# A change to a kernel

A Trainium2 kernel in Tile for eight cores. Each change is traced through the code before it is run; then its result is given, and at the end why.

## The inputs

From the reference program:

~~~python
D_MODEL = 1024
BATCH = 1
SEQ = 2048
DEPTH = 1
N_Q_HEADS = 16
N_KV_HEADS = 2
HEAD_DIM = 64
Q_GROUP = N_Q_HEADS // N_KV_HEADS
ATTN_WIDTH = N_Q_HEADS * HEAD_DIM
KV_WIDTH = N_KV_HEADS * HEAD_DIM
WINDOW = 128
BLOCK = 128
NEG_INF = -1e30
NUM_BUCKETS = 32
MAX_DISTANCE = 128
POOL_WINDOWS = (2, 4, 8, 16)
N_POOL_GROUPS = 4
POOL_WIDTH = D_MODEL
POOL_GROUP_WIDTH = POOL_WIDTH // N_POOL_GROUPS
DEEPNORM_ALPHA = (2 * DEPTH) ** 0.25
DEEPNORM_BETA = (8 * DEPTH) ** -0.25
LN_EPS = 1e-5
SPLITS = (ATTN_WIDTH, KV_WIDTH, KV_WIDTH, ATTN_WIDTH, POOL_WIDTH, POOL_WIDTH, D_MODEL, D_MODEL)
IN_WIDTH = sum(SPLITS)
kernel_name = "hybrid_swa_sink_pool_deepnorm_adaln"
_drawn_inputs = setup_float32
def setup_float32(seed: int = 0) -> dict:
    key = jax.random.key(0)
    ks = jax.random.split(key, 16)
    f32 = jnp.float32
    n = lambda k, shape: jax.random.normal(k, shape, f32)
    return {
        "x": n(ks[0], (BATCH, SEQ, D_MODEL)),
        "c": n(ks[1], (BATCH, D_MODEL)),
        "rel_bias": 0.5 * n(ks[2], (NUM_BUCKETS, N_Q_HEADS)),
        "w_ada": 0.1 * D_MODEL ** -0.5 * n(ks[3], (DEPTH, D_MODEL, 3 * D_MODEL)),
        "b_ada": 0.01 * n(ks[4], (DEPTH, 3 * D_MODEL)),
        "w_in": D_MODEL ** -0.5 * n(ks[5], (DEPTH, D_MODEL, IN_WIDTH)),
        "sinks": n(ks[6], (DEPTH, N_Q_HEADS)),
        "w_pool_mix": POOL_GROUP_WIDTH ** -0.5 * n(ks[7], (DEPTH, N_POOL_GROUPS, POOL_GROUP_WIDTH, POOL_GROUP_WIDTH)),
        "pool_scale": 1.0 + 0.1 * n(ks[8], (DEPTH, POOL_WIDTH)),
        "w_attn_proj": DEEPNORM_BETA * ATTN_WIDTH ** -0.5 * n(ks[9], (DEPTH, ATTN_WIDTH, D_MODEL)),
        "w_pool_proj": DEEPNORM_BETA * POOL_WIDTH ** -0.5 * n(ks[10], (DEPTH, POOL_WIDTH, D_MODEL)),
        "w_out": DEEPNORM_BETA * D_MODEL ** -0.5 * n(ks[11], (DEPTH, D_MODEL, D_MODEL)),
        "ln_gain": 1.0 + 0.02 * n(ks[12], (DEPTH, D_MODEL)),
        "ln_bias": 0.02 * n(ks[13], (DEPTH, D_MODEL)),
    }
def setup_float32(seed=0):
    import zlib
    import numpy as np
    out = dict(_drawn_inputs(seed))
    spreads = {}
    factors = {'c': 4.439,
     'rel_bias': 8.0,
     'w_ada': 4.447,
     'b_ada': 8.0,
     'sinks': 8.0,
     'pool_scale': 7.063,
     'w_attn_proj': 3.191,
     'ln_gain': 2.89,
     'ln_bias': 2.747}
    for name, (base, spread) in spreads.items():
        noise = np.random.default_rng([zlib.crc32(name.encode()), seed]).standard_normal(out[name].shape)
        drawn = base * np.exp(spread * noise) if base else spread * noise
        out[name] = __import__('jax').numpy.asarray(drawn.astype(out[name].dtype))
    for name, factor in factors.items():
        out[name] = (out[name] * factor).astype(out[name].dtype)
    return out
def setup_inputs():
    return {k: jnp.asarray(v).astype(jnp.bfloat16) for k, v in setup_float32(0).items()}
~~~

## The kernel

This version passes the check below.

~~~python
import math
import ml_dtypes
import numpy as np
from concourse import bass, mybir
from concourse.libnrt import (
    PhysicalAddress,
    get_dma_mask_from_physical,
    logical_to_physical_core_id,
)
F32 = mybir.dt.float32
BF16 = mybir.dt.bfloat16
U16 = mybir.dt.uint16
ACT = mybir.ActivationFunctionType
ALU = mybir.AluOpType
D = 1024
KC = 8
H = 16
ALPHA = 2.0 ** 0.25
EPS = 1e-5
BIG = 1e30
NWIN = 11
PIECES = ((0, 64), (64, 64), (128, 64), (192, 32), (224, 32))
NP = len(PIECES)
class InOrder:
    def __init__(self, tc, engine):
        self._tc = tc
        self._engine = engine
    def __getattr__(self, name):
        call = getattr(self._engine, name)
        def issue(*args, **kwargs):
            return self._tc.keep_in_program_order(call(*args, **kwargs))
        return issue
WINDOWS = (2, 4, 8, 16)
AXES = ("core_a", "core_b", "hbm")
def input_shard_spec():
    return {
        "w_ada": (None, None, AXES),
        "b_ada": (None, AXES),
    }
def _bucket(dist):
    d = np.maximum(dist, 1).astype(np.float32)
    large = 16 + (np.log(d / np.float32(16)) / np.float32(math.log(128 / 16)) * np.float32(16)).astype(np.int32)
    large = np.minimum(large, 31)
    return np.where(dist < 16, dist, large)
def _constants():
    m = np.arange(256)
    onehot = -(np.arange(32)[:, None] == _bucket(m % 128)[None, :]).astype(np.float32)
    i = np.arange(128)
    upper = (i[None, :] > i[:, None]).astype(np.float32)
    consts = np.zeros((128, 128 * 4), np.float32)
    half = 0.5 * (i[:, None] % 64 == i[None, :] % 64)
    quart = 0.25 * (i[:, None] % 32 == i[None, :] % 32)
    pairs = np.concatenate([half, half * np.where(i[:, None] < 64, 1.0, -1.0), quart], axis=1).astype(np.float32)
    consts[:, 0:128] = np.eye(128)
    consts[:, 128:256] = upper
    consts[:, 256:384] = upper.T
    consts[:, 384:512] = 1.0 - upper.T
    perpid = np.zeros((8, 66), np.float32)
    for p in range(8):
        for g, w in enumerate(WINDOWS):
            t = np.arange(16)
            perpid[p, g * 16:(g + 1) * 16] = w / np.minimum(t + 1, w) if p == 0 else 1.0
        perpid[p, 64] = 0.0 if p == 0 else 1.0
        perpid[p, 65] = BIG if p == 0 else 0.0
    return (
        onehot.astype(ml_dtypes.bfloat16),
        consts.astype(ml_dtypes.bfloat16),
        upper.astype(np.uint16),
        perpid,
        pairs,
    )
def kernel(tc, ins, outs):
    nc = tc.nc
    pe, act, dve, pool, sp = (InOrder(tc, e) for e in (nc.tensor, nc.scalar, nc.vector, nc.gpsimd, nc.sync))
    out = outs[0]
    x, c, rel_bias = ins["x"], ins["c"], ins["rel_bias"]
    w_in = ins["w_in"][0]
    onehot_np, consts_np, upper_np, perpid_np, pairs_np = _constants()
    onehot_d = nc.inline_tensor(onehot_np, name="k_onehot")
    consts_d = nc.inline_tensor(consts_np, name="k_consts")
    upper_d = nc.inline_tensor(upper_np, name="k_upper")
    perpid_d = nc.inline_tensor(perpid_np, name="k_perpid")
    pairs_d = nc.inline_tensor(pairs_np, name="k_pairs")
    import contextlib
    es = contextlib.ExitStack()
    with es:
        sb = es.enter_context(tc.sbuf_pool(name="sb", bufs=1))
        ps = es.enter_context(tc.psum_pool(name="ps", bufs=1))
        def T(shape, dt, name, **kw):
            return sb.tile(shape, dt, name=name, **kw)
        PO = tc.keep_in_program_order
        warm = T([1, 1], F32, "warm")
        nc.vector.memset(warm[:], 0.0)
        nc.scalar.activation(warm[:], warm[:], ACT.Tanh)
        c_sb = T([128, 8], BF16, "c_sb")
        nc.sync.dma_start(c_sb[:], c[0, :].rearrange("(p j) -> p j", j=8))
        wada = T([128, 8, 384], BF16, "wada", tag="tm")
        wada_v = ins["w_ada"][0].rearrange("(p j) n -> p j n", j=8)
        for i in range(2):
            nc.sync.dma_start(wada[:, 4 * i:4 * i + 4, :], wada_v[:, 4 * i:4 * i + 4, :])
        onehot = T([32, 256], BF16, "onehot")
        nc.scalar.dma_start(onehot[:], onehot_d[:, :])
        rb = T([32, H], BF16, "rb")
        nc.scalar.dma_start(rb[:], rel_bias[:, :])
        bada = T([128, 3], BF16, "bada")
        with nc.allow_non_contiguous_dma(reason="small vector"):
            nc.scalar.dma_start(bada[:], ins["b_ada"][0, :].rearrange("(f p) -> p f", p=128))
        consts = T([128, 4, 128], BF16, "consts")
        nc.scalar.dma_start(consts[:], consts_d[:, :].rearrange("p (a b) -> p a b", a=4))
        ident = consts[:, 0, :]
        mgt = consts[:, 1, :]
        mTp = consts[:, 2, :]
        mTc = consts[:, 3, :]
        pid = nc.sync.partition_id()
        xt = T([128, 3, D], BF16, "xt")
        x0 = x[0]
        nc.sync.dma_start(xt[:, 1:3, :], x0[bass.ds(pid * 256, 256), :].rearrange("(t p) d -> p t d", p=128))
        nc.sync.dma_start(xt[:, 0, :], x0[bass.ds(((pid * 2 + 15) % 16) * 128, 128), :])
        w_kv = T([128, 8, 256], BF16, "w_kv")
        perpid = T([128, 66], F32, "perpid")
        upper = T([128, 128], U16, "upper")
        sinks = T([128, H], BF16, "sinks")
        nc.scalar.dma_start(sinks[:], ins["sinks"][0:1, :].to_broadcast([128, H]))
        flag = perpid[:, 64:65]
        negflag = perpid[:, 65:66]
        def wtile(name):
            return sb.tile([128, 8, 512], BF16, name=name, tag="win", bufs=NWIN)
        class W:
            def __init__(self, name, src):
                v = src.rearrange("(k p) n -> p k n", p=128)
                self.v = v
                self.name = name
                self.h = []
            def load(self, i, pieces=1):
                t = wtile(self.name)
                self.h.append(t)
                n = 512 // pieces
                for q in range(pieces):
                    PO(nc.sync.dma_start(t[:, :, q * n:(q + 1) * n], self.v[:, :, i * 512 + q * n:i * 512 + (q + 1) * n]))
            def col(self, k, c0, n=128):
                return self.h[c0 // 512][:, k, c0 % 512:c0 % 512 + n]
        th_c = T([128, 8], F32, "th_c")
        silc = T([128, 8], F32, "silc")
        silb = T([128, 8], BF16, "silb")
        act.activation(th_c[:], c_sb[:], ACT.Tanh, scale=0.5)
        dve.scalar_tensor_tensor(silc[:], th_c[:], 1.0, c_sb[:], ALU.add, ALU.mult)
        dve.tensor_scalar(silb[:], silc[:], 0.5, None, ALU.mult)
        negb1 = T([128, H, 128], BF16, "negb1")
        def bias_block(jb):
            bp = ps.tile([128, 32, H], F32, name="bias_ps", tag="s", bufs=2)
            for jj in range(32):
                j = jb * 32 + jj
                pe.matmul(bp[:, jj, :], onehot[:, 128 - j:256 - j], rb[:], start=True, stop=True)
            return bp
        def bias_evac(jb, bp):
            src = bp[:].rearrange("p j h -> p h j")
            dst = negb1[:, :, jb * 32:(jb + 1) * 32]
            if jb:
                act.copy(dst, src)
            else:
                dve.tensor_copy(dst, src)
        bias_evac(0, bias_block(0))
        mod_ps = ps.tile([128, 3], F32, name="mod_ps", tag="g", bufs=3)
        for f in range(3):
            for j in range(8):
                pe.matmul(mod_ps[:, f:f + 1], wada[:, j, f * 128:(f + 1) * 128], silb[:, j:j + 1], start=(j == 0), stop=(j == 7))
        mine = T([128, 3], F32, "mine")
        dve.tensor_tensor(mine[:], mod_ps[:], bada[:], ALU.add)
        every = T([128, 8, 3], F32, "every")
        w_q = W("w_q", w_in[:, 0:1024])
        w_ag = W("w_ag", w_in[:, 1280:2304])
        w_pin = W("w_pin", w_in[:, 2304:3328])
        w_pg = W("w_pg", w_in[:, 3328:4352])
        w_ma = W("w_ma", w_in[:, 4352:5376])
        w_mp = W("w_mp", w_in[:, 5376:6400])
        w_ap = W("w_ap", ins["w_attn_proj"][0])
        w_pp = W("w_pp", ins["w_pool_proj"][0])
        w_out = W("w_out", ins["w_out"][0])
        with tc.collective(replica_groups=[list(range(8))], shared_outs=[every[:]], sems=1) as cc:
            (recv,) = cc.sems
            cc.remote_dma_broadcast_einops(every[:], mine[:], remote_sem=recv, repeat="R p f -> S p R f")
            PO(nc.gpsimd.tensor_copy(w_kv[:, 0, 0:1], mine[:, 0:1]))
            cc.wait_inc(recv, 16, acquire=[every[:]])
        nc.sync.dma_start(w_kv[:], w_in[:, 1024:1280].rearrange("(k p) n -> p k n", p=128))
        w_q.load(0, 2)
        PO(nc.sync.dma_start(perpid[:], perpid_d[bass.ds(pid, 1), :].to_broadcast([128, 66])))
        PO(nc.sync.dma_start(upper[:], upper_d[:, :]))
        w_q.load(1, 2)
        for wt in (w_ag, w_pin):
            wt.load(0)
            wt.load(1)
        wmix = T([128, 4, 2, 256], BF16, "wmix")
        sp.dma_start(wmix[:], ins["w_pool_mix"][0].rearrange("g (a p) n -> p g a n", p=128))
        pscale_b = T([128, 8], BF16, "pscale_b")
        with nc.allow_non_contiguous_dma(reason="small vector"):
            sp.dma_start(pscale_b[:], ins["pool_scale"][0, :].rearrange("(k p) -> p k", p=128))
        for wt in (w_pg, w_ma, w_mp):
            wt.load(0)
            wt.load(1)
        for i in range(2):
            w_ap.load(i)
            w_pp.load(i)
        gain = T([128, 512], BF16, "gain")
        lnb = T([128, 512], BF16, "lnb")
        for hf in range(2):
            hs = slice(hf * 512, (hf + 1) * 512)
            sp.dma_start(gain[hf * 64:(hf + 1) * 64, :], ins["ln_gain"][0:1, hs].to_broadcast([64, 512]))
            sp.dma_start(lnb[hf * 64:(hf + 1) * 64, :], ins["ln_bias"][0:1, hs].to_broadcast([64, 512]))
        gain4 = T([128, 256], BF16, "gain4")
        lnb4 = T([128, 256], BF16, "lnb4")
        for hf in range(4):
            hs = slice(hf * 256, (hf + 1) * 256)
            sp.dma_start(gain4[hf * 32:(hf + 1) * 32, :], ins["ln_gain"][0:1, hs].to_broadcast([32, 256]))
            sp.dma_start(lnb4[hf * 32:(hf + 1) * 32, :], ins["ln_bias"][0:1, hs].to_broadcast([32, 256]))
        pairs = T([128, 3, 128], F32, "pairs")
        sp.dma_start(pairs[:], pairs_d[:, :].rearrange("p (a b) -> p a b", a=3))
        w_out.load(0)
        w_out.load(1)
        ev = every[:].rearrange("p r f -> p (r f)")
        negsink = T([128, H], F32, "negsink")
        dve.tensor_scalar(negsink[:], sinks[:], -1.0, None, ALU.mult)
        bias_evac(1, bias_block(1))
        xT = T([128, KC, 384], BF16, "xT", tag="xp")
        for kp in range(4):
            pt = ps.tile([128, 2, 384], BF16, name="xT_ps", tag="s", bufs=2)
            for a in range(2):
                for t in (1, 2, 0):
                    pe.transpose(pt[:, a, t * 128:(t + 1) * 128], xt[:, t, (2 * kp + a) * 128:(2 * kp + a + 1) * 128], ident)
            if kp % 2:
                act.copy(xT[:, 2 * kp:2 * kp + 2, :], pt[:])
            else:
                dve.tensor_copy(xT[:, 2 * kp:2 * kp + 2, :], pt[:])
        b2 = bias_block(2)
        b3 = bias_block(3)
        kk = T([128, 2, 384], BF16, "kk")
        vv = T([128, 3, 128], BF16, "vv")
        ones = T([128, 128], BF16, "ones")
        pool.memset(ones[:], 1.0)
        scol = T([128, 8], F32, "scol")
        dve.tensor_scalar(scol[:], ev[:, 8:16], 1.0, None, ALU.add)
        uT = T([128, KC, 384], BF16, "uT")
        for k in range(KC):
            if k % 3 == 2:
                act.activation(uT[:, k, :], xT[:, k, :], ACT.Identity, bias=ev[:, k:k + 1], scale=scol[:, k:k + 1])
            else:
                dve.tensor_scalar(uT[:, k, :], xT[:, k, :], scol[:, k:k + 1], ev[:, k:k + 1], ALU.mult, ALU.add)
        k_ps = ps.tile([128, 384], F32, name="k_ps", tag="g", bufs=3)
        for k in range(KC):
            pe.matmul(k_ps[:], w_kv[:, k, 0:128], uT[:, k, :], start=(k == 0), stop=(k == 7))
        for g in range(2):
            act.copy(kk[0:64, g, :], k_ps[g * 64:(g + 1) * 64, :])
            dve.tensor_copy(kk[64:128, g, :], k_ps[g * 64:(g + 1) * 64, :])
        v_ps = ps.tile([128, 3, 128], F32, name="v_ps", tag="g", bufs=3)
        for t in range(3):
            for k in range(KC):
                pe.matmul(v_ps[:, t, :], uT[:, k, t * 128:(t + 1) * 128], w_kv[:, k, 128:256], start=(k == 0), stop=(k == 7))
        dve.tensor_scalar(vv[:], v_ps[:], 0.5, None, ALU.mult)
        bias_evac(2, b2)
        bias_evac(3, b3)
        negb0 = T([128, H, 128], BF16, "negb0")
        mfl = T([128, 128], BF16, "mfl")
        pool.tensor_scalar(mfl[:], mgt, negflag, None, ALU.mult)
        for hh in range(2):
            hs = slice(hh * 8, hh * 8 + 8)
            pool.tensor_tensor(negb0[:, hs, :], negb1[:, hs, :], mfl[:].unsqueeze(1).to_broadcast([128, 8, 128]), ALU.add)
        qT = T([128, 8, 256], BF16, "qT", tag="qy")
        sga = T([128, 8, 256], BF16, "sga")
        sgp = T([128, 8, 256], BF16, "sgp")
        tm = T([128, 8, 2, 256], F32, "tm")
        pin = T([128, 8, 272], BF16, "pin", tag="xp")
        pooled = T([128, 8, 256], BF16, "pooled")
        gaT = T([128, 8, 256], BF16, "gaT")
        gpT = T([128, 8, 256], BF16, "gpT")
        pscale = T([128, 8], F32, "pscale")
        def dense_mm(wt, cp):
            pt = ps.tile([128, 2, 256], F32, name="dense_ps", tag="g", bufs=3)
            for a in range(2):
                for k in range(KC):
                    pe.matmul(pt[:, a, :], wt.col(k, cp * 256 + a * 128), uT[:, k, 128:384], start=(k == 0), stop=(k == 7))
            return pt
        def u_q(cp):
            pt = dense_mm(w_q, cp)
            return lambda: act.mul(qT[:, 2 * cp:2 * cp + 2, :], pt[:], -0.125)
        def u_gate(wl, dst, cp):
            pt = dense_mm(wl, cp)
            def evac():
                tg = sb.tile([128, 2, 256], F32, name="tg", tag="tg", bufs=2)
                act.activation(tg[:], pt[:], ACT.Tanh, scale=0.5)
                dve.scalar_tensor_tensor(dst[:, 2 * cp:2 * cp + 2, :], tg[:], 1.0, pt[:], ALU.add, ALU.mult)
            return evac
        def u_m(wl, which, cp):
            pt = dense_mm(wl, cp)
            return lambda: act.activation(tm[:, 2 * cp:2 * cp + 2, which, :], pt[:], ACT.Tanh, scale=0.5)
        def u_pin(gi):
            pts = []
            for ch in (2 * gi, 2 * gi + 1):
                pt = ps.tile([128, 272], F32, name="pin_ps", tag="g", bufs=3)
                for k in range(KC):
                    pe.matmul(pt[:], w_pin.col(k, ch * 128), uT[:, k, 112:384], start=(k == 0), stop=(k == 7))
                pts.append(pt)
                act.copy(pin[:, ch, :], pt[:])
            def evac():
                two = pin[:, 2 * gi:2 * gi + 2, :]
                pool.tensor_scalar(two[:, :, 0:16], two[:, :, 0:16], flag, None, ALU.mult)
                w = 1
                lo = 0
                src = two
                while w < WINDOWS[gi]:
                    nxt = sb.tile([128, 2, 272], F32, name="ptree", tag="ptree", bufs=2)
                    pool.tensor_tensor(nxt[:, :, lo + w:272], src[:, :, lo + w:272], src[:, :, lo:272 - w], ALU.add)
                    lo += w
                    w *= 2
                    src = nxt
                corr = perpid[:, gi * 16:(gi + 1) * 16].unsqueeze(1).to_broadcast([128, 2, 16])
                pool.tensor_tensor(src[:, :, 16:32], src[:, :, 16:32], corr, ALU.mult)
                pool.tensor_scalar(src[:, :, 16:272], src[:, :, 16:272], 1.0 / w, None, ALU.mult)
                pool.tensor_tensor(pooled[:, 2 * gi:2 * gi + 2, :], src[:, :, 16:272], two[:, :, 16:272], ALU.subtract)
            return evac
        def mix(gi):
            pt = ps.tile([128, 2, 256], F32, name="mix_ps", tag="g", bufs=3)
            for a in range(2):
                for b in range(2):
                    pe.matmul(pt[:, a, :], wmix[:, gi, b, a * 128:(a + 1) * 128], pooled[:, 2 * gi + b, :], start=(b == 0), stop=(b == 1))
            for a in range(2):
                oc = 2 * gi + a
                dve.scalar_tensor_tensor(gpT[:, oc, :], pt[:, a, :], pscale[:, oc:oc + 1], sgp[:, oc, :], ALU.mult, ALU.mult)
        st_ = {}
        def A(b, g, half):
            if half == 0:
                st_[(b, g)] = (
                    sb.tile([128, 8], F32, name="negm", tag="negm", bufs=3),
                    sb.tile([128, 8], F32, name="rsum", tag="rsum", bufs=3),
                    sb.tile([128, 8], F32, name="ske", tag="ske", bufs=3),
                    sb.tile([128, 8, 128], BF16, name="P", tag="P", bufs=3),
                )
            negm, rsum, ske, P = st_[(b, g)]
            negb = negb0 if b == 0 else negb1
            sp_ = ps.tile([128, 2, 2, 256], F32, name="s_ps", tag="s", bufs=2)
            for pr in range(2):
                for e in range(2):
                    hp = slice(e * 64, (e + 1) * 64)
                    pe.matmul(sp_[:, e, pr, :], qT[hp, g * 4 + half * 2 + pr, b * 128:(b + 1) * 128], kk[hp, g, b * 128:b * 128 + 256], start=True, stop=True)
            def post():
                dve.copy_predicated(sp_[:, :, :, 128:256], upper[:].unsqueeze(1).unsqueeze(1).to_broadcast([128, 2, 2, 128]), sp_[:, :, :, 0:128])
                nS = sb.tile([128, 4, 128], F32, name="nS", tag="nS", bufs=2)
                for a in range(4):
                    hl = half * 4 + a
                    h = g * 8 + hl
                    dve.tensor_tensor_reduce(out=nS[:, a, :], in0=sp_[:, a % 2, a // 2, 128:256], in1=negb[:, h, :], scale=1.0, scalar=negsink[:, h:h + 1], op0=ALU.add, op1=ALU.min, accum_out=negm[:, hl:hl + 1])
                    act.activation(P[:, hl, :], nS[:, a, :], ACT.Exp, bias=negm[:, hl:hl + 1], scale=-1.0, accum_out=rsum[:, hl:hl + 1])
                if half:
                    sk = sb.tile([128, 8], F32, name="sk", tag="sk", bufs=2)
                    dve.tensor_tensor(sk[:], negm[:], negsink[:, g * 8:(g + 1) * 8], ALU.subtract)
                    act.activation(ske[:], sk[:], ACT.Exp)
            return post
        def N(b, g):
            negm, rsum, ske, P = st_[(b, g)]
            def post():
                den = sb.tile([128, 8], F32, name="den", tag="den", bufs=2)
                dve.tensor_tensor(den[:], rsum[:], ske[:], ALU.add)
                rden = sb.tile([128, 8], F32, name="rden", tag="rden", bufs=2)
                dve.reciprocal(rden[:], den[:])
                for hl in range(8):
                    dve.tensor_scalar(P[:, hl, :], P[:, hl, :], rden[:, hl:hl + 1], None, ALU.mult)
            return post
        PT_t = {}
        def TR(b, g):
            P = st_[(b, g)][3]
            pt = ps.tile([128, 8, 128], BF16, name="pt_ps", tag="pt", bufs=1)
            for hl in range(8):
                pe.transpose(pt[:, hl, :], P[:, hl, :], ident)
            def post():
                PTp = sb.tile([128, 8, 128], BF16, name="PTp", tag="PTp", bufs=2)
                PTc = sb.tile([128, 8, 128], BF16, name="PTc", tag="PTc", bufs=2)
                dve.tensor_tensor(PTp[:], pt[:], mTp.unsqueeze(1).to_broadcast([128, 8, 128]), ALU.mult)
                dve.tensor_tensor(PTc[:], pt[:], mTc.unsqueeze(1).to_broadcast([128, 8, 128]), ALU.mult)
                PT_t[(b, g)] = (PTp, PTc)
            return post
        def V(b, g):
            PTp, PTc = PT_t[(b, g)]
            av = ps.tile([128, 4, 128], F32, name="av_ps", tag="g", bufs=3)
            for n, (tt, PT) in enumerate(((b, PTp), (b + 1, PTc))):
                for e in range(2):
                    pe.matmul(av[e * 64:(e + 1) * 64, :, :], vv[:, tt, g * 64:(g + 1) * 64], PT[:, e::2, :], start=(n == 0), stop=(n == 1))
            return lambda: dve.tensor_tensor(gaT[:, g * 4:(g + 1) * 4, b * 128:(b + 1) * 128], av[:], sga[:, g * 4:(g + 1) * 4, b * 128:(b + 1) * 128], ALU.mult)
        gcol = T([128, 8], F32, "gcol")
        gdiag = sb.tile([128, 8, 128], BF16, name="gdiag", tag="PTp", bufs=2)
        gbc = T([128, D], BF16, "gbc")
        def gate_diag():
            pool.tensor_scalar(gcol[:], ev[:, 16:24], 1.0, 0.5 / ALPHA, ALU.add, ALU.mult)
            pool.tensor_tensor(gdiag[:], ident.unsqueeze(1).to_broadcast([128, 8, 128]), gcol[:].unsqueeze(2).to_broadcast([128, 8, 128]), ALU.mult)
            pool.tensor_scalar(pscale[:], pscale_b[:], 0.5, None, ALU.mult)
        def gate_mm(i):
            gp = ps.tile([128, 4, 128], F32, name="gate_ps", tag="g", bufs=3)
            pe.matmul(gp[:], ones[:], gdiag[:, 4 * i:4 * i + 4, :], start=True, stop=True)
            return lambda: act.copy(gbc[:, i * 512:(i + 1) * 512], gp[:].rearrange("p a b -> p (a b)"))
        ag = lambda i: u_gate(w_ag, sga, i)
        pg = lambda i: u_gate(w_pg, sgp, i)
        ma = lambda i: u_m(w_ma, 0, i)
        mp = lambda i: u_m(w_mp, 1, i)
        plan = [
            (lambda: u_q(0), []),
            (lambda: u_q(1), []),
            (lambda: u_q(2), [lambda: A(0, 0, 0)]),
            (lambda: u_q(3), [lambda: A(0, 0, 1)]),
            (lambda: ag(0), [lambda: A(1, 0, 0)]),
            (lambda: ag(1), [lambda: N(0, 0), lambda: gate_mm(0), lambda: gate_mm(1)]),
            (lambda: ag(2), [lambda: A(1, 0, 1)]),
            (lambda: ag(3), [lambda: A(0, 1, 0)]),
            (lambda: u_pin(0), [lambda: N(1, 0)]),
            (lambda: u_pin(1), [lambda: A(0, 1, 1)]),
            (lambda: u_pin(2), [lambda: TR(0, 0)]),
            (lambda: u_pin(3), [lambda: A(1, 1, 0)]),
            (lambda: pg(0), [lambda: V(0, 0), lambda: N(0, 1)]),
            (lambda: pg(1), [lambda: A(1, 1, 1)]),
            (lambda: pg(2), [lambda: TR(1, 0)]),
            (lambda: pg(3), [lambda: V(1, 0), lambda: N(1, 1)]),
            (lambda: ma(0), [lambda: TR(0, 1)]),
            (lambda: ma(1), [lambda: V(0, 1)]),
            (lambda: ma(2), [lambda: TR(1, 1)]),
            (lambda: ma(3), [lambda: V(1, 1)]),
        ]
        pending = None
        for unit, extra in plan:
            if pending is not None:
                pending()
            posts = [e() for e in extra]
            nxt = unit()
            for p in posts:
                p()
            pending = nxt
            if unit is plan[1][0]:
                gate_diag()
        for i in range(4):
            nxt = mp(i)
            pending()
            mix(i)
            pending = nxt
        pending()
        eps_t = T([128, 1], F32, "eps_t")
        dve.memset(eps_t[:], EPS / (ALPHA * ALPHA))
        one_t = T([128, 1], F32, "one_t")
        dve.memset(one_t[:], 1.0)
        warm2 = T([128, 1], F32, "warm2")
        act.activation(warm2[:], tm[:, 7, 1, 255:256], ACT.Sqrt, bias=one_t[:], scale=0.0)
        for hf in range(2):
            for k in range(KC):
                pool.tensor_tensor(w_out.h[hf][:, k, :], w_out.h[hf][:, k, :], gbc[:, hf * 512:(hf + 1) * 512], ALU.mult)
        yT = T([128, 8, 256], BF16, "yT", tag="qy")
        rcv, osb = [], []
        for q, (t0, n) in enumerate(PIECES):
            r_t = sb.tile([128, 8, 8 * n], BF16, name="rcv", tag="win", bufs=NWIN)
            pool.memset(r_t[:].rearrange("p r d -> p (r d)").bitcast(mybir.dt.uint32), 0)
            rcv.append(r_t)
            osb.append(T([128, 8 * n], BF16, f"osb{q}"))
        group = [list(range(8))]
        def proj(t0, n, dcs):
            ts = slice(t0, t0 + n)
            for dc in dcs:
                pp = ps.tile([128, 2, n], F32, name="proj_ps", tag="g", bufs=3)
                for w, (wt, src) in enumerate(((w_ap, gaT), (w_pp, gpT))):
                    for k in range(KC):
                        pe.matmul(pp[:, w, :], wt.col(k, dc * 128), src[:, k, ts], start=(k == 0), stop=(k == 7))
                y2 = sb.tile([128, 2, n], F32, name="y2", tag="y2", bufs=2)
                dve.scalar_tensor_tensor(y2[:], tm[:, dc, :, ts], 1.0, pp[:], ALU.add, ALU.mult)
                dve.tensor_tensor(yT[:, dc, ts], y2[:, 0, :], y2[:, 1, :], ALU.add)
        def z_mm(q):
            t0, n = PIECES[q]
            parts = 128 // n
            w = 8 * n
            t, r0 = t0 // 128, t0 % 128
            zp = ps.tile([128, w], F32, name="z_ps", tag="s", bufs=2)
            for k in range(-1, KC):
                for hf in range(parts):
                    if k < 0:
                        lhs, rhs = ident[:, r0:r0 + n], xt[:, 1 + t, hf * w:(hf + 1) * w]
                    else:
                        lhs, rhs = yT[:, k, t0:t0 + n], w_out.col(k, hf * w, w)
                    pe.matmul(zp[hf * n:(hf + 1) * n, :], lhs, rhs, start=(k < 0), stop=(k == 7))
            return zp
        def ln_stats(q, zp):
            n = PIECES[q][1]
            st = sb.tile([128, 6], F32, name="st", tag="st", bufs=2)
            dve.bn_stats(st[:], zp[:])
            mv = sb.tile([128, 3], F32, name="mv", tag="mv", bufs=2)
            dve.bn_aggr(mv[:, 0:2], st[:])
            tp = ps.tile([128, 3], F32, name="stat_ps", tag="pt", bufs=1)
            if n == 64:
                pe.matmul(tp[:, 0:2], pairs[:, 0, :], mv[:, 0:2], start=True, stop=True)
                pe.matmul(tp[:, 2:3], pairs[:, 1, :], mv[:, 0:1], start=True, stop=True)
            else:
                dve.tensor_tensor(mv[:, 2:3], mv[:, 0:1], mv[:, 0:1], ALU.mult)
                pe.matmul(tp[:], pairs[:, 2, :], mv[:], start=True, stop=True)
            return tp
        def ln_apply(q, zp, tp):
            n = PIECES[q][1]
            w = 8 * n
            ts_ = sb.tile([128, 3], F32, name="stat", tag="stat", bufs=2)
            dve.tensor_copy(ts_[:], tp[:])
            std = sb.tile([128, 1], F32, name="std", tag="std", bufs=2)
            var = sb.tile([128, 1], F32, name="var", tag="var", bufs=2)
            if n == 64:
                dve.scalar_tensor_tensor(var[:], ts_[:, 2:3], ts_[:, 2:3], ts_[:, 1:2], ALU.mult, ALU.add)
                act.activation(std[:], var[:], ACT.Sqrt, bias=eps_t[:], scale=1.0)
            else:
                t1 = sb.tile([128, 1], F32, name="t1", tag="t1", bufs=2)
                dve.scalar_tensor_tensor(t1[:], ts_[:, 0:1], ts_[:, 0:1], ts_[:, 2:3], ALU.mult, ALU.subtract)
                dve.scalar_tensor_tensor(var[:], t1[:], 0.0, ts_[:, 1:2], ALU.min, ALU.subtract)
                act.activation(std[:], var[:], ACT.Sqrt, bias=eps_t[:], scale=-1.0)
            o1 = sb.tile([128, w], F32, name="o1", tag="tg", bufs=2)
            dve.scalar_tensor_tensor(o1[:], zp[:], ts_[:, 0:1], (gain if n == 64 else gain4)[:], ALU.subtract, ALU.mult)
            rstd = sb.tile([128, 1], F32, name="rstd", tag="rstd", bufs=2)
            dve.reciprocal(rstd[:], std[:])
            dve.scalar_tensor_tensor(osb[q][:], o1[:], rstd[:], (lnb if n == 64 else lnb4)[:], ALU.mult, ALU.add)
            send(q)
        def send(q):
            dst = rcv[q][:]
            sem = tcc.sems[q]
            for arm in tc.SwitchCoreId([mybir.EngineType.Pool], n=128):
                rank = arm.logical % 8
                base = arm.logical - rank
                phys = [logical_to_physical_core_id(base + r, arm.node_id_4) for r in range(8)]
                if rank == 0:
                    if q == 0:
                        tcc.wait_entry_barrier(synchronizes=[r[:] for r in rcv])
                    total = sum(bin(get_dma_mask_from_physical(phys[r], phys[0])).count("1") for r in range(1, 8))
                    tcc.wait_inc(sem, total, acquire=[dst])
                else:
                    pa = PhysicalAddress.from_phys(phys[0], node_id=arm.node_id_4)
                    tcc.remote_dma(
                        dst[:, rank, :], osb[q][:], remote_sem=sem, pid=pa.pnc, routing_id=pa.rid,
                        dma_engine_mask=get_dma_mask_from_physical(phys[rank], phys[0]),
                    )
            t0, n = PIECES[q]
            parts = 128 // n
            ov = out[0].rearrange("(r t) (h d) -> h t r d", r=8, h=parts)[:, t0:t0 + n]
            for hf in range(parts):
                sp.dma_start(ov[hf, :, 0, :], osb[q][hf * n:(hf + 1) * n, :])
            for hf in range(parts):
                eng = act if q == NP - 1 and hf % 2 else sp
                eng.dma_start(ov[hf, :, 1:8, :], rcv[q][hf * n:(hf + 1) * n, 1:8, :])
        with tc.collective(replica_groups=group, shared_outs=[r[:] for r in rcv], sems=NP) as tcc:
            proj(0, 128, range(8))
            proj(128, 64, range(0, 2))
            z0 = z_mm(0)
            proj(128, 64, range(2, 3))
            s0 = ln_stats(0, z0)
            proj(128, 64, range(3, 4))
            ln_apply(0, z0, s0)
            z1 = z_mm(1)
            proj(128, 64, range(4, 5))
            s1 = ln_stats(1, z1)
            proj(128, 64, range(5, 8))
            ln_apply(1, z1, s1)
            proj(192, 64, range(0, 2))
            z2 = z_mm(2)
            proj(192, 64, range(2, 3))
            s2 = ln_stats(2, z2)
            proj(192, 64, range(3, 4))
            ln_apply(2, z2, s2)
            proj(192, 64, range(4, 8))
            z3 = z_mm(3)
            z4 = z_mm(4)
            s3 = ln_stats(3, z3)
            ln_apply(3, z3, s3)
            s4 = ln_stats(4, z4)
            ln_apply(4, z4, s4)
~~~

## The check

Each version is built for the chip and then run in the instruction-level simulator with its race detector on. The run must end, and the outputs must be finite and agree with the reference within bounds. A version can fail by a data race, a semaphore race, a deadlock, NaN or inf, wrong values, a read of memory that it has not written, or a refusal by the build. The simulator fills memory that was never written with NaN and refuses most reads of bytes that still belong to an earlier tile. Tile gives a tile its slot at its first write; tiles of one tag take their slots in the order in which the code first writes them, while other ready work may be reordered; a deadlock over slots is found when the kernel is built.

## Change 1, to the kernel above

~~~diff
--- before.py
+++ after.py
@@ -89,6 +89,12 @@
         def T(shape, dt, name, **kw):
             return sb.tile(shape, dt, name=name, **kw)
         PO = tc.keep_in_program_order
+        idle = T([128, 512], BF16, "idle")
+        nc.vector.memset(idle[:], 0.0)
+        def keep_warm(n):
+            for _ in range(n):
+                wp = ps.tile([128, 512], F32, name="warm_ps", tag="pt", bufs=1)
+                pe.matmul(wp[:], idle[:, 0:128], idle[:], start=True, stop=True)
         warm = T([1, 1], F32, "warm")
         nc.vector.memset(warm[:], 0.0)
         nc.scalar.activation(warm[:], warm[:], ACT.Tanh)
@@ -155,10 +161,11 @@
         def bias_evac(jb, bp):
             src = bp[:].rearrange("p j h -> p h j")
             dst = negb1[:, :, jb * 32:(jb + 1) * 32]
-            if jb:
+            if jb % 2:
                 act.copy(dst, src)
             else:
                 dve.tensor_copy(dst, src)
+        keep_warm(8)
         bias_evac(0, bias_block(0))
         mod_ps = ps.tile([128, 3], F32, name="mod_ps", tag="g", bufs=3)
         for f in range(3):
@@ -219,19 +226,20 @@
         ev = every[:].rearrange("p r f -> p (r f)")
         negsink = T([128, H], F32, "negsink")
         dve.tensor_scalar(negsink[:], sinks[:], -1.0, None, ALU.mult)
-        bias_evac(1, bias_block(1))
-        xT = T([128, KC, 384], BF16, "xT", tag="xp")
-        for kp in range(4):
-            pt = ps.tile([128, 2, 384], BF16, name="xT_ps", tag="s", bufs=2)
-            for a in range(2):
-                for t in (1, 2, 0):
-                    pe.transpose(pt[:, a, t * 128:(t + 1) * 128], xt[:, t, (2 * kp + a) * 128:(2 * kp + a + 1) * 128], ident)
-            if kp % 2:
-                act.copy(xT[:, 2 * kp:2 * kp + 2, :], pt[:])
-            else:
-                dve.tensor_copy(xT[:, 2 * kp:2 * kp + 2, :], pt[:])
-        b2 = bias_block(2)
-        b3 = bias_block(3)
+        for jb in range(1, 4):
+            bias_evac(jb, bias_block(jb))
+            keep_warm(1)
+        xts = []
+        for kp in range(2):
+            pt = ps.tile([128, 4, 512], BF16, name="xT_ps", tag="s", bufs=2)
+            for t0, t1 in ((1, 3), (0, 1)):
+                for a in range(4):
+                    for t in range(t0, t1):
+                        pe.transpose(pt[:, a, t * 128:(t + 1) * 128], xt[:, t, (4 * kp + a) * 128:(4 * kp + a + 1) * 128], ident)
+                if kp == 0:
+                    keep_warm(1)
+            xts.append(pt)
+        keep_warm(4)
         kk = T([128, 2, 384], BF16, "kk")
         vv = T([128, 3, 128], BF16, "vv")
         ones = T([128, 128], BF16, "ones")
@@ -240,10 +248,11 @@
         dve.tensor_scalar(scol[:], ev[:, 8:16], 1.0, None, ALU.add)
         uT = T([128, KC, 384], BF16, "uT")
         for k in range(KC):
-            if k % 3 == 2:
-                act.activation(uT[:, k, :], xT[:, k, :], ACT.Identity, bias=ev[:, k:k + 1], scale=scol[:, k:k + 1])
+            src = xts[k // 4][:, k % 4, 0:384]
+            if k % 2:
+                act.activation(uT[:, k, :], src, ACT.Identity, bias=ev[:, k:k + 1], scale=scol[:, k:k + 1])
             else:
-                dve.tensor_scalar(uT[:, k, :], xT[:, k, :], scol[:, k:k + 1], ev[:, k:k + 1], ALU.mult, ALU.add)
+                dve.tensor_scalar(uT[:, k, :], src, scol[:, k:k + 1], ev[:, k:k + 1], ALU.mult, ALU.add)
         k_ps = ps.tile([128, 384], F32, name="k_ps", tag="g", bufs=3)
         for k in range(KC):
             pe.matmul(k_ps[:], w_kv[:, k, 0:128], uT[:, k, :], start=(k == 0), stop=(k == 7))
@@ -255,8 +264,6 @@
             for k in range(KC):
                 pe.matmul(v_ps[:, t, :], uT[:, k, t * 128:(t + 1) * 128], w_kv[:, k, 128:256], start=(k == 0), stop=(k == 7))
         dve.tensor_scalar(vv[:], v_ps[:], 0.5, None, ALU.mult)
-        bias_evac(2, b2)
-        bias_evac(3, b3)
         negb0 = T([128, H, 128], BF16, "negb0")
         mfl = T([128, 128], BF16, "mfl")
         pool.tensor_scalar(mfl[:], mgt, negflag, None, ALU.mult)
@@ -267,7 +274,7 @@
         sga = T([128, 8, 256], BF16, "sga")
         sgp = T([128, 8, 256], BF16, "sgp")
         tm = T([128, 8, 2, 256], F32, "tm")
-        pin = T([128, 8, 272], BF16, "pin", tag="xp")
+        pin = T([128, 8, 272], BF16, "pin")
         pooled = T([128, 8, 256], BF16, "pooled")
         gaT = T([128, 8, 256], BF16, "gaT")
         gpT = T([128, 8, 256], BF16, "gpT")
@@ -280,25 +287,31 @@
             return pt
         def u_q(cp):
             pt = dense_mm(w_q, cp)
-            return lambda: act.mul(qT[:, 2 * cp:2 * cp + 2, :], pt[:], -0.125)
+            def evac():
+                act.mul(qT[:, 2 * cp:2 * cp + 2, :], pt[:], -0.125)
+            return evac
         def u_gate(wl, dst, cp):
             pt = dense_mm(wl, cp)
             def evac():
                 tg = sb.tile([128, 2, 256], F32, name="tg", tag="tg", bufs=2)
                 act.activation(tg[:], pt[:], ACT.Tanh, scale=0.5)
-                dve.scalar_tensor_tensor(dst[:, 2 * cp:2 * cp + 2, :], tg[:], 1.0, pt[:], ALU.add, ALU.mult)
+                return lambda: dve.scalar_tensor_tensor(dst[:, 2 * cp:2 * cp + 2, :], tg[:], 1.0, pt[:], ALU.add, ALU.mult)
             return evac
         def u_m(wl, which, cp):
             pt = dense_mm(wl, cp)
-            return lambda: act.activation(tm[:, 2 * cp:2 * cp + 2, which, :], pt[:], ACT.Tanh, scale=0.5)
+            def evac():
+                act.activation(tm[:, 2 * cp:2 * cp + 2, which, :], pt[:], ACT.Tanh, scale=0.5)
+            return evac
         def u_pin(gi):
             pts = []
+            wpin = sb.tile([128, 2, 256], BF16, name="wpin", tag="wpin", bufs=2)
             for ch in (2 * gi, 2 * gi + 1):
                 pt = ps.tile([128, 272], F32, name="pin_ps", tag="g", bufs=3)
                 for k in range(KC):
                     pe.matmul(pt[:], w_pin.col(k, ch * 128), uT[:, k, 112:384], start=(k == 0), stop=(k == 7))
                 pts.append(pt)
                 act.copy(pin[:, ch, :], pt[:])
+                act.mul(wpin[:, ch % 2, :], pt[:, 16:272], float(WINDOWS[gi]))
             def evac():
                 two = pin[:, 2 * gi:2 * gi + 2, :]
                 pool.tensor_scalar(two[:, :, 0:16], two[:, :, 0:16], flag, None, ALU.mult)
@@ -313,17 +326,18 @@
                     src = nxt
                 corr = perpid[:, gi * 16:(gi + 1) * 16].unsqueeze(1).to_broadcast([128, 2, 16])
                 pool.tensor_tensor(src[:, :, 16:32], src[:, :, 16:32], corr, ALU.mult)
-                pool.tensor_scalar(src[:, :, 16:272], src[:, :, 16:272], 1.0 / w, None, ALU.mult)
-                pool.tensor_tensor(pooled[:, 2 * gi:2 * gi + 2, :], src[:, :, 16:272], two[:, :, 16:272], ALU.subtract)
+                pool.tensor_tensor(pooled[:, 2 * gi:2 * gi + 2, :], src[:, :, 16:272], wpin[:], ALU.subtract)
             return evac
         def mix(gi):
             pt = ps.tile([128, 2, 256], F32, name="mix_ps", tag="g", bufs=3)
             for a in range(2):
                 for b in range(2):
                     pe.matmul(pt[:, a, :], wmix[:, gi, b, a * 128:(a + 1) * 128], pooled[:, 2 * gi + b, :], start=(b == 0), stop=(b == 1))
-            for a in range(2):
-                oc = 2 * gi + a
-                dve.scalar_tensor_tensor(gpT[:, oc, :], pt[:, a, :], pscale[:, oc:oc + 1], sgp[:, oc, :], ALU.mult, ALU.mult)
+            def post():
+                for a in range(2):
+                    oc = 2 * gi + a
+                    dve.scalar_tensor_tensor(gpT[:, oc, :], pt[:, a, :], pscale[:, oc:oc + 1], sgp[:, oc, :], ALU.mult, ALU.mult)
+            return post
         st_ = {}
         def A(b, g, half):
             if half == 0:
@@ -389,11 +403,18 @@
         def gate_diag():
             pool.tensor_scalar(gcol[:], ev[:, 16:24], 1.0, 0.5 / ALPHA, ALU.add, ALU.mult)
             pool.tensor_tensor(gdiag[:], ident.unsqueeze(1).to_broadcast([128, 8, 128]), gcol[:].unsqueeze(2).to_broadcast([128, 8, 128]), ALU.mult)
-            pool.tensor_scalar(pscale[:], pscale_b[:], 0.5, None, ALU.mult)
         def gate_mm(i):
             gp = ps.tile([128, 4, 128], F32, name="gate_ps", tag="g", bufs=3)
             pe.matmul(gp[:], ones[:], gdiag[:, 4 * i:4 * i + 4, :], start=True, stop=True)
             return lambda: act.copy(gbc[:, i * 512:(i + 1) * 512], gp[:].rearrange("p a b -> p (a b)"))
+        def w_out_scale(k0, k1):
+            def post():
+                for k in range(k0, k1):
+                    dve.tensor_tensor(w_out.h[1][:, k, :], w_out.h[1][:, k, :], gbc[:, 512:1024], ALU.mult)
+            return post
+        def pool_scale_cols():
+            for gi in range(4):
+                pool.tensor_scalar(pscale[:, 2 * gi:2 * gi + 2], pscale_b[:, 2 * gi:2 * gi + 2], 0.5 / WINDOWS[gi], None, ALU.mult)
         ag = lambda i: u_gate(w_ag, sga, i)
         pg = lambda i: u_gate(w_pg, sgp, i)
         ma = lambda i: u_m(w_ma, 0, i)
@@ -404,7 +425,7 @@
             (lambda: u_q(2), [lambda: A(0, 0, 0)]),
             (lambda: u_q(3), [lambda: A(0, 0, 1)]),
             (lambda: ag(0), [lambda: A(1, 0, 0)]),
-            (lambda: ag(1), [lambda: N(0, 0), lambda: gate_mm(0), lambda: gate_mm(1)]),
+            (lambda: ag(1), [lambda: N(0, 0)]),
             (lambda: ag(2), [lambda: A(1, 0, 1)]),
             (lambda: ag(3), [lambda: A(0, 1, 0)]),
             (lambda: u_pin(0), [lambda: N(1, 0)]),
@@ -415,44 +436,46 @@
             (lambda: pg(1), [lambda: A(1, 1, 1)]),
             (lambda: pg(2), [lambda: TR(1, 0)]),
             (lambda: pg(3), [lambda: V(1, 0), lambda: N(1, 1)]),
-            (lambda: ma(0), [lambda: TR(0, 1)]),
-            (lambda: ma(1), [lambda: V(0, 1)]),
+            (lambda: ma(0), [lambda: TR(0, 1), lambda: gate_mm(0)]),
+            (lambda: ma(1), [lambda: V(0, 1), lambda: gate_mm(1)]),
             (lambda: ma(2), [lambda: TR(1, 1)]),
             (lambda: ma(3), [lambda: V(1, 1)]),
+            (lambda: mp(0), [lambda: w_out_scale(0, 4)]),
+            (lambda: mp(1), [lambda: mix(0), lambda: w_out_scale(4, 8)]),
+            (lambda: mp(2), [lambda: mix(1)]),
+            (lambda: mp(3), [lambda: mix(2)]),
         ]
         pending = None
         for unit, extra in plan:
-            if pending is not None:
-                pending()
+            late = pending() if pending is not None else None
             posts = [e() for e in extra]
-            nxt = unit()
+            pending = unit()
             for p in posts:
                 p()
-            pending = nxt
+            if late is not None:
+                late()
             if unit is plan[1][0]:
                 gate_diag()
-        for i in range(4):
-            nxt = mp(i)
-            pending()
-            mix(i)
-            pending = nxt
-        pending()
+            if unit is plan[10][0]:
+                pool_scale_cols()
         eps_t = T([128, 1], F32, "eps_t")
         dve.memset(eps_t[:], EPS / (ALPHA * ALPHA))
         one_t = T([128, 1], F32, "one_t")
         dve.memset(one_t[:], 1.0)
+        for k in range(KC):
+            pool.tensor_tensor(w_out.h[0][:, k, :], w_out.h[0][:, k, :], gbc[:, 0:512], ALU.mult)
+        mix3 = mix(3)
+        pending()
+        mix3()
         warm2 = T([128, 1], F32, "warm2")
         act.activation(warm2[:], tm[:, 7, 1, 255:256], ACT.Sqrt, bias=one_t[:], scale=0.0)
-        for hf in range(2):
-            for k in range(KC):
-                pool.tensor_tensor(w_out.h[hf][:, k, :], w_out.h[hf][:, k, :], gbc[:, hf * 512:(hf + 1) * 512], ALU.mult)
         yT = T([128, 8, 256], BF16, "yT", tag="qy")
-        rcv, osb = [], []
+        rcv = []
         for q, (t0, n) in enumerate(PIECES):
             r_t = sb.tile([128, 8, 8 * n], BF16, name="rcv", tag="win", bufs=NWIN)
-            pool.memset(r_t[:].rearrange("p r d -> p (r d)").bitcast(mybir.dt.uint32), 0)
+            flat = r_t[:].rearrange("p r d -> p (r d)").bitcast(mybir.dt.uint32)
+            (dve if q == 2 else pool).memset(flat, 0)
             rcv.append(r_t)
-            osb.append(T([128, 8 * n], BF16, f"osb{q}"))
         group = [list(range(8))]
         def proj(t0, n, dcs):
             ts = slice(t0, t0 + n)
@@ -484,7 +507,7 @@
             dve.bn_stats(st[:], zp[:])
             mv = sb.tile([128, 3], F32, name="mv", tag="mv", bufs=2)
             dve.bn_aggr(mv[:, 0:2], st[:])
-            tp = ps.tile([128, 3], F32, name="stat_ps", tag="pt", bufs=1)
+            tp = ps.tile([128, 3], F32, name="stat_ps", tag="g", bufs=3)
             if n == 64:
                 pe.matmul(tp[:, 0:2], pairs[:, 0, :], mv[:, 0:2], start=True, stop=True)
                 pe.matmul(tp[:, 2:3], pairs[:, 1, :], mv[:, 0:1], start=True, stop=True)
@@ -511,7 +534,7 @@
             dve.scalar_tensor_tensor(o1[:], zp[:], ts_[:, 0:1], (gain if n == 64 else gain4)[:], ALU.subtract, ALU.mult)
             rstd = sb.tile([128, 1], F32, name="rstd", tag="rstd", bufs=2)
             dve.reciprocal(rstd[:], std[:])
-            dve.scalar_tensor_tensor(osb[q][:], o1[:], rstd[:], (lnb if n == 64 else lnb4)[:], ALU.mult, ALU.add)
+            dve.scalar_tensor_tensor(rcv[q][:, 0, :], o1[:], rstd[:], (lnb if n == 64 else lnb4)[:], ALU.mult, ALU.add)
             send(q)
         def send(q):
             dst = rcv[q][:]
@@ -528,40 +551,36 @@
                 else:
                     pa = PhysicalAddress.from_phys(phys[0], node_id=arm.node_id_4)
                     tcc.remote_dma(
-                        dst[:, rank, :], osb[q][:], remote_sem=sem, pid=pa.pnc, routing_id=pa.rid,
+                        dst[:, rank, :], dst[:, 0, :], remote_sem=sem, pid=pa.pnc, routing_id=pa.rid,
                         dma_engine_mask=get_dma_mask_from_physical(phys[rank], phys[0]),
                     )
             t0, n = PIECES[q]
             parts = 128 // n
             ov = out[0].rearrange("(r t) (h d) -> h t r d", r=8, h=parts)[:, t0:t0 + n]
             for hf in range(parts):
-                sp.dma_start(ov[hf, :, 0, :], osb[q][hf * n:(hf + 1) * n, :])
-            for hf in range(parts):
                 eng = act if q == NP - 1 and hf % 2 else sp
-                eng.dma_start(ov[hf, :, 1:8, :], rcv[q][hf * n:(hf + 1) * n, 1:8, :])
+                eng.dma_start(ov[hf], rcv[q][hf * n:(hf + 1) * n])
         with tc.collective(replica_groups=group, shared_outs=[r[:] for r in rcv], sems=NP) as tcc:
             proj(0, 128, range(8))
             proj(128, 64, range(0, 2))
             z0 = z_mm(0)
-            proj(128, 64, range(2, 3))
+            proj(128, 64, range(2, 4))
             s0 = ln_stats(0, z0)
-            proj(128, 64, range(3, 4))
+            proj(128, 64, range(4, 6))
             ln_apply(0, z0, s0)
             z1 = z_mm(1)
-            proj(128, 64, range(4, 5))
+            proj(128, 64, range(6, 8))
             s1 = ln_stats(1, z1)
-            proj(128, 64, range(5, 8))
+            proj(192, 64, range(0, 2))
             ln_apply(1, z1, s1)
-            proj(192, 64, range(0, 2))
             z2 = z_mm(2)
-            proj(192, 64, range(2, 3))
+            proj(192, 64, range(2, 5))
             s2 = ln_stats(2, z2)
-            proj(192, 64, range(3, 4))
+            proj(192, 64, range(5, 8))
             ln_apply(2, z2, s2)
-            proj(192, 64, range(4, 8))
             z3 = z_mm(3)
             z4 = z_mm(4)
             s3 = ln_stats(3, z3)
+            s4 = ln_stats(4, z4)
             ln_apply(3, z3, s3)
-            s4 = ln_stats(4, z4)
             ln_apply(4, z4, s4)
~~~

### Trace

1. The hunks, in the diff's order.
 - `idle` and `keep_warm`: a new tile, plus `warm_ps` on PSUM tag `pt`.
 - `bias_evac`: engine by parity. `keep_warm(8)` precedes block 0.
 - Bias blocks 1-3 are evacuated before the transposes. `xT` goes, and two `xT_ps` tiles of [128,4,512] BF16 stay in tag `s` and are read by the `uT` loop.
 - `pin` loses tag `xp`.
 - `u_q`, `u_gate`, `u_m` and `mix` return closures. `wpin` is new, and the division by w moves into `pscale`.
 - `gate_mm` moves to `ma(0)` and `ma(1)`, so `gdiag` (tag `PTp`) lives longer. Half of the `w_out` scaling moves to DVE.
 - The `mp` units join the plan, with a `late` step.
 - `osb` goes. `rcv[q][:, 0, :]` takes the result, and DVE clears `rcv[2]`.
 - `stat_ps` moves to tag `g`. Output DMAs are merged and the tail is reordered.

2. PSUM space. Tag `s`: `s_ps` is 2·2·256·4 = 4096 B, and `xT_ps` is 4·512·2 = 4096 B, so 2 slots of 2 banks. Tag `g` has 3 banks. Tag `pt`: `warm_ps` is 512·4 = 2048 B, one bank. The sum is 4+3+1 = 8 banks, which fits.

3. SBUF. `xp` (6144 B) becomes `pin` (4352 B); `idle` adds 1024 and `wpin` adds 2·1024. `osb` frees 3·1024+2·512 = 4096. Usage falls by 2816 B.

4. `keep_warm`. Does it read unwritten bytes? `nc.vector.memset(idle[:], 0.0)` covers all of `idle`. Nothing reads `warm_ps`, so its slot frees after its own matmul. Matmuls complete in program order by the Trainium skill's TensorE page, so the last of them precedes `pt_ps` in the same bank.

5. `xT_ps`. Each transpose writes 128 BF16 columns at a·1024 + t·256 bytes. a = 0,1 sit in the first bank and a = 2,3 in the second, so none crosses. Unit step, even length and 4-byte starts suit the PE transpose write. `uT` reads `0:384`, and t = 1,2,0 write all of it; columns 384-511 are never read. For k = 0 to 7 the index `xts[k // 4][:, k % 4]` matches chunk `4 * kp + a`.

6. Can ACT (k=1) and DVE (k=0) read the first bank together? The Trainium skill's PSUM page counts read against read as a collision. Both reads belong to one tile, and Tile serializes any same-bank pair of two engines within a tensor. The kp=1 transposes use other banks. No overlap remains.

7. Slots of `s`: bias 0 to 3, then `xT_ps` 0 and 1, then `s_ps`. Each bias block is evacuated before the next in program order, and both `xT_ps` finish at `uT`, ahead of `A(0,0,0)`. Every release precedes its waiter.

8. `g` with `late`. At `ma(0)`: the `pg(3)` tile is live until `late()`, `gate_mm(0)` until its post, and the unit makes three. At `ma(1)`: `pending()` evacuates `ma(0)` first; the other two were read in the previous trip; `V(0,1)`, `gate_mm(1)` and the unit take three. At `pg(3)`: `pg(2)` still live, `V(1,0)`, the unit: three. At `u_pin(0)`: `ag(3)` plus two `pin_ps`, the latter evacuated inside the unit. At `mp(1)`: mix and unit. No allocation needs a release issued after it.

9. Does `gdiag` starve `PTp`, which has bufs=2? It holds one slot from `gate_diag()` until `gate_mm(1)` at `ma(1)`. The rest: `TR(0,0)` takes the other slot at `u_pin(2)`, freed by `V(0,0)` at `pg(0)`; `TR(1,0)` at `pg(2)`, freed at `pg(3)`; `TR(0,1)` at `ma(0)`, freed at `ma(1)`; `TR(1,1)` at `ma(2)`. Never more than one beside `gdiag`. A strict rotation would make `PTp(1,0)` wait for `gdiag` while `gate_mm(1)` stands behind `V(1,0)` on PE, but Tile allocates from a free pool, and the slot left by `V(0,0)` is free. One slot is enough.

10. Pool values. The window sum, corrected by w/min(t+1,w), minus w·x equals w times the old difference. `wpin` is BF16 of a power of two times `pt[:, 16:272]`, exactly w times `pin`. `pscale` columns 2gi and 2gi+1 carry 0.5/WINDOWS[gi], and `mix` uses oc = 2gi+a. `pool_scale_cols` runs after `plan[10]`, and the first mix post is at `mp(1)`. The factors cancel. `wpin` has two buffers; gi=2 reuses the one released by the evac of gi=0, issued before `u_pin(1)`.

11. Gate scaling. `gbc[:, 512:1024]` is written by the `gate_mm(1)` post at `ma(1)`; DVE scales `h[1]` k = 0-3 at `mp(0)` and 4-7 at `mp(1)`. Pool scales `h[0]` after the plan. All eight k of both halves are scaled once, before `z_mm(0)`. `w_out.h[1]` is the 18th `win` tile and needs seven releases, up to `w_pg.h[0]`, whose uses `pg(0)` and `pg(1)` are over.

12. Last mix and `rcv`. `mix(3)` reads `pooled` from the evac run at `pg(0)`, and `sgp` ended in `late()` at `ma(0)`. `mix3()` completes `gpT` before `proj`. `rcv` tiles 19 to 23 need `win` releases through `w_mp.h[1]`, whose matmuls are already issued. `rcv[2]` as uint32 on DVE is a legal SBUF memset.

13. `rcv[q][:, 0, :]` as result and source. Could a remote write strike it? Senders write `dst[:, rank, :]` with rank 1 to 7 on rank 0; slot 0 is disjoint. The local clear, DVE write, `remote_dma` read and output DMA touch one tracked tile. On rank 0 `wait_inc(sem, total, acquire=[dst])` still precedes the output DMA. The DVE clear of `rcv[2]` is among the accesses covered by `synchronizes=[r[:] for r in rcv]`. The DVE write of `rcv[0]` now sits inside the collective ahead of `wait_entry_barrier`; its bytes meet no remote write. Later DVE writes may wait for `send(0)`, which needs only the peers' piece 0, so there is no circle.

14. Merged output: `ov[hf]` is [n, 8, 8n], as is `rcv[q][hf*n:(hf+1)*n]`. Slot 0 carries what `osb` carried.

15. Tail. z0 and z1 need tokens 0-127, z2 needs 128-191 for dc 0-7 (ranges 0-2, 2-4, 4-6, 6-8 all precede it), z3 and z4 need 192-255 (0-2, 2-5, 5-8 precede). One `stat_ps` leaves two `g` slots for `proj`; s3 and s4 together take two with no `proj` after. Tags `st` and `mv` have two buffers. `z3` and `z4` use slots freed by `ln_apply` of 1 and 2.

16. No step ends in a fault. The riskiest new access is the DVE write into the shared `rcv[q][:, 0, :]`, closed by senders addressing only `dst[:, rank, :]` with rank ≥ 1 and by the tile's own tracking; next is the long-lived `gdiag`, closed by the early `V(0,0)` release. The forecast is a pass, with some doubt about how the collective treats a local write before its barrier.

Verdict before the run: it passes the check (chance of passing: 77 in 100).

### Result

The version passed the check.

## Why change 1 passed

A near version read memory that it had not written, or went out of bounds:

~~~text
concourse.bass_interp.WorkerFailure: Worker process crashed during simulation: 1 (exit code 1), 2 (exit code 1), 3 (exit code 1), 4 (exit code 1), 5 (exit code 1), 6 (exit code 1), 7 (exit code 1), 8 (exit code 1)
Worker 1 raised RuntimeError: Attempt to read data for sbuf tensor pscale_497 (id: 66) accessed memory that's uninitialized
(The other workers' errors are in this exception's `raised`, and on stderr.)
~~~

From that version to this one:

~~~diff
--- before.py
+++ after.py
@@ -413,4 +413,7 @@
                     dve.tensor_tensor(w_out.h[1][:, k, :], w_out.h[1][:, k, :], gbc[:, 512:1024], ALU.mult)
             return post
+        def pool_scale_cols():
+            for gi in range(4):
+                pool.tensor_scalar(pscale[:, 2 * gi:2 * gi + 2], pscale_b[:, 2 * gi:2 * gi + 2], 0.5 / WINDOWS[gi], None, ALU.mult)
         ag = lambda i: u_gate(w_ag, sga, i)
         pg = lambda i: u_gate(w_pg, sgp, i)
@@ -454,6 +457,6 @@
             if unit is plan[1][0]:
                 gate_diag()
-        for gi in range(4):
-            pool.tensor_scalar(pscale[:, 2 * gi:2 * gi + 2], pscale_b[:, 2 * gi:2 * gi + 2], 0.5 / WINDOWS[gi], None, ALU.mult)
+            if unit is plan[10][0]:
+                pool_scale_cols()
         eps_t = T([128, 1], F32, "eps_t")
         dve.memset(eps_t[:], EPS / (ALPHA * ALPHA))
~~~

The place that could most easily have broken is `pscale`. The change deletes its old write from `gate_diag` and also moves three of the four mixes into the plan. The posts of `mix(0)`, `mix(1)` and `mix(2)` therefore read `pscale[:, oc:oc + 1]` inside the loop, in the `mp(1)`, `mp(2)` and `mp(3)` trips, plan entries 21 to 23.

The line that keeps it right is `if unit is plan[10][0]:` with `pool_scale_cols()`. Entry 10 is `u_pin(2)`, so all eight columns are written eleven trips before the first read. Tile derives the Pool-to-DVE wait from that earlier write.

The near version held the same arithmetic in a `for gi in range(4):` after the loop. Its first three mixes came ahead of any write of the tile, so there was no producer to wait for. The message names `pscale_497` as uninitialized. It does not name the reader; that is likely the `scalar_tensor_tensor` in the post of `mix(0)`. Only `mix(3)` would have read after the write.

The rule, a scale tile that the kernel computes must be written in program order before its first read, comes from the code's order and the message. The factor `0.5 / WINDOWS[gi]` is the same in both versions, so only the position of the write differs. On a chip the near version would take stale bytes as a scale; not run.

The trace in hindsight. The forecast was right. Step 10 decided it: it places `pool_scale_cols` after `plan[10]` and the first mix post at `mp(1)`, which is the order the near version lacked. Step 16 ranked other accesses as riskier.

Step 13 is false in "Later DVE writes may wait for send(0), which needs only the peers' piece 0". `wait_inc` executes nothing by default, and its count binds later accesses of `acquire=[dst]`, here `rcv[0]`. The later result writes go to `rcv[1]` to `rcv[4]`; what could hold them is the entry barrier, which lists every `rcv`, not piece 0. The conclusion of no circle stands.

Step 9 rested on slots being taken from a free pool, and step 16 left the write before the barrier open. The pass settles both for the build and simulator.

To carry over. When a change moves readers of a small scale tile earlier in an issue plan and also deletes its old write, find the trip of the new write and of the first read, and check that the write is issued first.
